# A change to a kernel

A Trainium2 kernel in raw Bass for eight cores. Each change is traced through the code before it is run; then its result is given, and at the end why.

## The inputs

From the reference program:

~~~python
D_MODEL = 1024
BATCH = 8
SEQ = 2048
DEPTH = 1
CHUNK = 64
HEAD_DIM = 64
D_FF = 2816
EPS = 1e-6
NEG_INF = -1e30
H_A = 8
KV_A = 2
G_A = H_A // KV_A
WINDOW_A = 128
BACK_A = WINDOW_A // CHUNK
H_B = 8
BACK_B = 8
REL_CLIP = 128
N_REL = 2 * REL_CLIP + 1
QA = H_A * HEAD_DIM
KVA = KV_A * HEAD_DIM
QB = H_B * HEAD_DIM
D_IN = QA + 2 * KVA + 3 * QB
SPLITS = (QA, QA + KVA, QA + 2 * KVA, QA + 2 * KVA + QB, QA + 2 * KVA + 2 * QB)
D_MIX = QA + QB
N_MOD = 9
kernel_name = "hybrid_chunk_causal_swa_sink_relbias_macaron"
def setup_inputs(seed: int = 0) -> dict:
    key = jax.random.key(seed)
    ks = jax.random.split(key, 32)
    f32 = jnp.float32
    def w(k, shape, fan_in, mult=1.0):
        return jax.random.normal(k, shape, f32) * (mult * fan_in ** -0.5)
    def gain(k, n):
        return 1.0 + 0.05 * jax.random.normal(k, (DEPTH, n), f32)
    def bias(k, n):
        return 0.02 * jax.random.normal(k, (DEPTH, n), f32)
    return {
        "x": jax.random.normal(ks[0], (BATCH, SEQ, D_MODEL), f32),
        "c": jax.random.normal(ks[1], (BATCH, D_MODEL), f32),
        "w_ada": w(ks[2], (DEPTH, D_MODEL, N_MOD * D_MODEL), D_MODEL, 0.3),
        "b_ada": bias(ks[3], N_MOD * D_MODEL),
        "g_pre_ffn1": gain(ks[4], D_MODEL),
        "w_gate1": w(ks[5], (DEPTH, D_MODEL, D_FF), D_MODEL),
        "w_up1": w(ks[6], (DEPTH, D_MODEL, D_FF), D_MODEL),
        "w_down1": w(ks[7], (DEPTH, D_FF, D_MODEL), D_FF),
        "g_post_ffn1": gain(ks[8], D_MODEL),
        "g_pre_mix": gain(ks[9], D_MODEL),
        "w_in": w(ks[10], (DEPTH, D_MODEL, D_IN), D_MODEL),
        "b_in": bias(ks[11], D_IN),
        "sinks_a": jax.random.normal(ks[12], (DEPTH, H_A), f32),
        "rel_bias_b": 0.5 * jax.random.normal(ks[13], (DEPTH, H_B, N_REL), f32),
        "g_grp_a": gain(ks[14], QA),
        "g_grp_b": gain(ks[15], QB),
        "w_out": w(ks[16], (DEPTH, D_MIX, D_MODEL), D_MIX),
        "b_out": bias(ks[17], D_MODEL),
        "g_post_mix": gain(ks[18], D_MODEL),
        "g_pre_ffn2": gain(ks[19], D_MODEL),
        "w_gate2": w(ks[20], (DEPTH, D_MODEL, D_FF), D_MODEL),
        "w_up2": w(ks[21], (DEPTH, D_MODEL, D_FF), D_MODEL),
        "w_down2": w(ks[22], (DEPTH, D_FF, D_MODEL), D_FF),
        "g_post_ffn2": gain(ks[23], D_MODEL),
    }
~~~

## The kernel

This version passes the check below. Parts that the changes do not touch are left out, as marked.

~~~python
import numpy as np
from contextlib import ExitStack
import concourse.bass as bass
import concourse.mybir as mybir
from concourse.bass_utils import run_bass_kernel_spmd
F32 = mybir.dt.float32
BF16 = mybir.dt.bfloat16
AF = mybir.ActivationFunctionType
ALU = mybir.AluOpType
D = 1024
SEQ = 2048
DFF = 2816
NJ = DFF // 128
TPH = 8
NSLOT = 3
NFIRST = 7
# ... lines 17 to 22 stand in the diff
        self.cnt = {}
        self.last_w = {}
        self.readers = {}
# ... lines 26 to 31 stand in the diff
        if cur:
            self.reg_prev[region] = dict(cur)
            self.reg_cur[region] = {}
    def _need(self, eng, ev, needs):
        key, val = ev
        if self.known[eng].get(key, 0) >= val:
# ... lines 38 to 44 stand in the diff
            ev = self.last_w.get(r)
            if ev is not None:
                if eng == 'pe' and ev[0] == own:
                    continue
                self._need(eng, ev, needs)
        strict = eng != 'pe'
        for w in writes:
            ev = self.last_w.get(w)
# ... lines 53 to 84 left out
    idx = []
# ... lines 86 to 91 left out
    return np.array(idx, dtype=np.int64)
# ... lines 93 to 100 left out
    for ko, koff in enumerate((-1, 0)):
# ... lines 102 to 114 left out
def build_nc(stage=3, dbg=False):
    nc = bass.Bass("TRN2", target_bir_lowering=False)
    def din(name, shape, dt=F32):
        return nc.dram_tensor(name, list(shape), dt, kind="ExternalInput")
# ... lines 119 to 140 left out
    def sb(name, shape, dt):
        return es.enter_context(nc.sbuf_tensor(name, list(shape), dt))
    X = sb("X", [128, TPH, D], F32)
    HT = sb("HT", [128, 8, 1024], BF16)
    R1 = sb("R1", [128, 11264], F32)
    R2 = sb("R2", [128, 11264], F32)
# ... lines 147 to 151 left out
    GG = sb("GG", [128, 1024], F32)
# ... lines 153 to 155 left out
    XH = sb("XH", [128, 2, 1024], F32)
# ... lines 157 to 170 left out
    ST = sb("ST", [128, 128], F32)
    BHL = sb("BHL", [128, 1664], BF16)
    ONES = sb("ONES", [128, 128], BF16)
    PSALL = es.enter_context(nc.psum_tensor("psall", [128, 8, 512], F32))
# ... lines 175 to 193 left out
    QAT = R2b[:, 0:4096].rearrange("p (g t) -> p g t", t=1024)
    QBT = R2b[:, 4096:8192].rearrange("p (g t) -> p g t", t=1024)
    KBT = R2b[:, 8192:12288].rearrange("p (g t) -> p g t", t=1024)
    KAT = R2b[:, 12288:13312]
    VA = R2b[:, 13312:14352].rearrange("p (t e) -> p t e", e=130)
    VB = R2b[:, 14352:18512].rearrange("p (t e) -> p t e", e=520)
    NPT = 6
# ... lines 201 to 203 left out
    S = Sched()
# ... lines 205 to 212 left out
    ring_state = {'issued': 0, 'cycle': 0}
# ... lines 214 to 234 left out
    def ring_keys(i):
        assert ring_state['issued'] > i, (i, ring_state)
        return [("ring", ring_slot[i])] + slot_keys(ring_slot[i])
    def ring_release(i):
        ring_free[ring_slot[i]] = True
        ring_pump()
# ... lines 241 to 252 left out
    def plan_half(hf):
        plan = {}
        def add(tag, item, slot=None):
            plan[tag] = len(ring_items)
            ring_items.append(item)
            if slot is None:
                slot = ring_state['cycle']
                ring_state['cycle'] = (slot + 1) % NSLOT
            ring_slot.append(slot)
        def ada(i, hh, slot=None):
            add(("ada", i, hh), full(wada_d[2 * i + hh]), slot)
        for g in range(11):
            if hf == 0 and g in (8, 9):
                for n in ((0, 1) if g == 8 else (2, 3, 4, 5)):
                    ada(2 + n // 2, n % 2, 8 + n % 2)
            add(("gu", 0, g), full(wgu_d[0][g]), g if hf == 0 and 3 <= g < 8 else None)
# ... lines 269 to 275 stand in the diff
            add(("gu", 1, g), full(wgu_d[1][g]))
        for g in range(NFIRST):
            add(("gu", 1, g + 11), full(wgu_d[1][g]))
        if hf == 0:
            for n in range(4):
                r = (TPH + 2 * n) * 128
                add(("xp", n), xpair(x_d[r:r + 256, :].rearrange("(a p) d -> p a d", p=128)))
        return plan
    plans = [plan_half(0), plan_half(1)]
    def ps_key(i):
        return ("ps", i)
    def dma_sp(out, in_, writes, reads=(), ch=None, regions=()):
        S.op('sp', lambda e: e.dma_start(out=out, in_=in_), reads=reads, writes=writes,
             dma=ch, regions=regions)
    def x_load(t, r0, reads=()):
# ... lines 291 to 297 left out
        for n, (i, hh) in enumerate(((1, 0), (1, 1), (0, 0), (0, 1))):
# ... lines 299 to 337 left out
        for i, (dst, src, key) in enumerate(((MASK, maskB_d, ("qbp", 1)),
                                             (EB[:].rearrange("p a h q -> p (a h q)"), rbT_d, ("eb",)),
                                             (EA[:].rearrange("p a h q -> p (a h q)"), biasA_d, ("ea",)))):
# ... lines 341 to 347 left out
        bank = 7
        def fn(e):
            ins = None
            for cc in range(4):
                for k in range(8):
                    ins = e.matmul(PS[bank][:, cc:cc + 1], lhsT=lhs[:, k, cc * 128:(cc + 1) * 128],
                                   rhs=SC[:, k:k + 1], start=(k == 0), stop=(k == 7))
            return ins
# ... lines 356 to 361 left out
        idx = plans[0][("ada", i, hh)]
# ... lines 363 to 381 left out
    XBUF = [(XHB[:, 0, 0:1024], [("xh", 0)]), (XHB[:, 1, 0:1024], [("xh", 1)]),
            (YB[:], [("yb", 0), ("yb", 1)]), (SG1B, [("sg", 1)])]
    def rstd_act(c, c3):
        c2 = newst(1)
        S.op('act', lambda e: e.activation(out=ST[:, c2:c2 + 1], in_=ST[:, c:c + 1], func=AF.Sqrt, bias=EPSC[:, 0:1], scale=1.0),
             reads=[("st", c), ("epsc",)], writes=[("st", c2)])
        S.op('dve', lambda e: e.reciprocal(out=ST[:, c3:c3 + 1], in_=ST[:, c2:c2 + 1]),
             reads=[("st", c2)], writes=[("st", c3)])
    def rstd(c, c3, n=1):
# ... lines 391 to 397 stand in the diff
        front_scale(src, keys, xb, front_square(src, keys, root or rstd))
    def front_square(src, keys, root=rstd):
# ... lines 400 to 422 stand in the diff
        def fn(e):
            ins = None
            for k in range(8):
                bk, c0 = where(k)
# ... lines 427 to 433 stand in the diff
                     [("HT", t, k)], bk != bank)
    def start_block(s):
        for t in range(4):
            src, skeys = XBUF[t]
            front(X[:, t, :], [("X", t)], t, rstd_act)
            def fn(e, t=t, src=src):
                ins = None
                for k in range(8):
                    ins = e.transpose(out=PSB[:, k // 2, (k % 2) * 512 + t * 128:(k % 2) * 512 + (t + 1) * 128],
                                      in_=src[:, k * 128:(k + 1) * 128], identity=IDENTB[:])
                return ins
            S.op('pe', fn, reads=skeys + [("identb",)], writes=[ps_key(b) for b in range(4)])
    def start_block_evac(s):
        for k in range(8):
            mod_evac(s, k, HT[:, k, 0:512], PSB[:, k // 2, (k % 2) * 512:(k % 2) * 512 + 512], ps_key(k // 2),
# ... lines 449 to 471 stand in the diff
            if hf == 0:
                x_load(t, (TPH + t) * 128)
    def gu_order(n):
        o = [(g, jj, 0) for g in range(n) for jj in range(2)] + [(g, jj, 1) for g in range(n) for jj in range(2)]
        return o + [(g, jj, tb) for g in range(n, 11) for jj in range(2) for tb in range(2)]
# ... lines 477 to 479 left out
    def gu_phase(hf, f, order, hooks, after_g, wd_at):
        plan = plans[hf]
# ... lines 482 to 488 left out
        last = {}
        for i, (g, jj, tb) in enumerate(order):
            last[g] = i
        for i, (g, jj, tb) in enumerate(order):
# ... lines 493 to 501 left out
            def fn(e, rb=rb, jj=jj, tb=tb, bG=bG, bU=bU):
                ins = None
                for k in range(8):
                    e.matmul(PS[bG][:], lhsT=rb[:, k, jj * 128:(jj + 1) * 128],
                             rhs=HT[:, k, tb * 512:(tb + 1) * 512], start=(k == 0), stop=(k == 7))
                for k in range(8):
                    ins = e.matmul(PS[bU][:], lhsT=rb[:, k, 256 + jj * 128:256 + (jj + 1) * 128],
                                   rhs=HT[:, k, tb * 512:(tb + 1) * 512], start=(k == 0), stop=(k == 7))
                return ins
# ... lines 511 to 531 left out
                        def fn(e, t=t, hh=hh, bk=bk, g=g):
                            ins = None
                            for j in (2 * g, 2 * g + 1):
                                ins = e.matmul(PS[bk][:], lhsT=AT[:, t // 4, j, (t % 4) * 128:(t % 4 + 1) * 128],
                                               rhs=WD[:, j, hh * 512:(hh + 1) * 512], start=(j == 0), stop=(j == NJ - 1))
                            return ins
# ... lines 538 to 540 left out
                def fn(e, t=t, hh=hh, bk=bk):
                    ins = None
                    for j in range(NJ):
                        ins = e.matmul(PS[bk][:], lhsT=AT[:, t // 4, j, (t % 4) * 128:(t % 4 + 1) * 128],
                                       rhs=WD[:, j, hh * 512:(hh + 1) * 512], start=(j == 0), stop=(j == NJ - 1))
                    return ins
# ... lines 547 to 551 left out
    def mixer(hf):
        plan = plans[hf]
# ... lines 554 to 568 left out
        def proj_T(tag, g, dst3, gi, bcol, name, tb, bank):
            idx = plan[tag]
            slot = ring_slot[idx]
            def fn(e):
                ins = None
                for k in range(8):
                    ins = e.matmul(PS[bank][:], lhsT=RING[:, slot, k, g * 128:(g + 1) * 128],
# ... lines 576 to 582 stand in the diff
            idx = plan[tag]
            slot = ring_slot[idx]
            def fn(e):
                for k in range(8):
                    e.matmul(PS[bank][:], lhsT=HT[:, k, t * 128:(t + 1) * 128], rhs=RING[:, slot, k, 0:512],
# ... lines 588 to 594 stand in the diff
        def proj_VA(tag, t, bank):
            idx = plan[tag]
            slot = ring_slot[idx]
            def fn(e):
                for k in range(8):
                    e.matmul(PS[bank][:, 0:128], lhsT=HT[:, k, t * 128:(t + 1) * 128],
# ... lines 601 to 607 stand in the diff
        for v in (R2b[:, 18512:21584], QPX[:]):
            S.op('pool', (lambda e, v=v: e.memset(v, 0.0)), writes=[("qap", 0), ("qap", 1), ("qbp", 0), ("qbp", 1)],
                 regions=("R2",))
        S.op('pool', lambda e: e.memset(VA.rearrange("p t (h e) -> p t h e", e=65)[:, :, :, 64:65], 1.0),
             writes=[("vaones",)], regions=("R2",))
# ... lines 613 to 625 stand in the diff
                if tag == ("win", 1) and g == 2:
# ... lines 627 to 650 stand in the diff
                    ins = e.matmul(PS[bank][:], lhsT=RING[:, slot, k, part * 256 + jj * 128:part * 256 + (jj + 1) * 128],
# ... lines 652 to 658 stand in the diff
                S.op('dve', lambda e: e.scalar_tensor_tensor(out=SG[:, 1, :], in0=SG[:, 1, :], scalar=1.0, in1=PS[bank][:],
                                                             op0=ALU.add, op1=ALU.mult),
                     reads=[("sg", 1), ps_key(bank)], writes=[("sg", 1)])
            else:
                S.op('dve', lambda e: e.scalar_tensor_tensor(out=AT[:, 0, j, :], in0=SG[:, 1, :], scalar=0.5,
                                                             in1=PS[bank][:], op0=ALU.mult, op1=ALU.mult),
# ... lines 665 to 700 stand in the diff
            koA = [ko for ko in (-1, 0) if M + ko >= 0]
            koB = [ko for ko in (-4, -3, -2, -1, 0) if M + ko >= 0]
            lst = [("A", kv, ko) for kv in range(2) for ko in koA] + [("B", quad, ko) for ko in koB for quad in range(2)]
            for x, (kind, a, ko) in enumerate(lst):
                units.append((m, kind, a, ko, x, len(lst)))
        NU = len(units)
        SBANKS = (0, 1, 5)
        tyB = {0: 0, -1: 1, -2: 2, -3: 2, -4: 3}
        def kv_src(m, koff):
            mk = m + koff
            if mk >= 0:
                ka = KAT[:, mk * 128:(mk + 1) * 128]
                kb = lambda j: KBT[:, j, mk * 128:(mk + 1) * 128]
                kk = [("KAT", None, mk // 4)], [("KBT", j, mk // 4) for j in range(4)], [("VA", mk), ("vaones",)], [("VB", mk), ("vbones",)]
# ... lines 715 to 718 left out
            return ka, kb, VAP[:, pk, :], VBP[:, pk, :], [[("kvp", i)] for i in range(4)]
        def pads(m):
            qb_ = m % 2
            tl = slice(m * 128, (m + 1) * 128)
            qbv = QBP[qb_].rearrange("p (j r) q -> p j r q", r=2)
# ... lines 724 to 732 stand in the diff
            qb_ = m % 2
            sb_ = SBANKS[u % 3]
            pi = u % NPT
            if kind == "A":
                def fn(e):
                    e.matmul(PS[sb_][:], lhsT=IDENTB[:], rhs=EA[:, ko + 1, a * 4:(a + 1) * 4, :].rearrange("p h q -> p (h q)"),
                             start=True, stop=False)
                    return e.matmul(PS[sb_][:], lhsT=ka, rhs=QAP[qb_][:, a, :, :].rearrange("p g q -> p (g q)"),
                                    start=False, stop=True)
                rd = kk[0] + [("qap", qb_), ("ea",), ("identb",)]
            else:
                def fn(e):
                    ins = e.matmul(PS[sb_][:], lhsT=IDENTB[:],
                                   rhs=EB[:, tyB[ko], a * 4:(a + 1) * 4, :].rearrange("p h q -> p (h q)"),
                                   start=True, stop=False)
                    for jj in range(2):
                        j = a * 2 + jj
                        ins = e.matmul(PS[sb_][:, jj * 256:(jj + 1) * 256], lhsT=kb(j),
                                       rhs=QBP[qb_][:, 2 * j:2 * j + 2, :].rearrange("p h q -> p (h q)"),
# ... lines 752 to 758 stand in the diff
                pads(m + 1)
        started = set()
        def oslot(i, m):
            bank = 2 + i // 7
            first = (m, bank) not in started
            started.add((m, bank))
            return bank, (i % 7) * 65, first
        def pv_unit(u):
            m, kind, a, ko, x, n = units[u]
            ka, kb, va, vb, kk = kv_src(m, ko)
            pi = u % NPT
            slots = [oslot((8 if kind == "B" else 0) + 4 * a + i, m) for i in range(4)]
            def fn(e):
                ins = None
                for i in range(4):
                    bk, c, st_ = slots[i]
                    rhs = va[:, a * 65:(a + 1) * 65] if kind == "A" else vb[:, (4 * a + i) * 65:(4 * a + i + 1) * 65]
                    ins = e.matmul(PS[bk][:, c:c + 65], lhsT=PT[pi][:, i * 128:(i + 1) * 128], rhs=rhs, start=st_,
# ... lines 777 to 783 stand in the diff
            c = newst(16)
            stk = lambda c0, n: [("st", c0 + i) for i in range(n)]
            packs = ((2, 0, 7), (3, 7, 7), (4, 14, 2))
            for bk_, i0, nh in packs:
# ... lines 788 to 806 stand in the diff
            for grp in range(2):
# ... lines 808 to 814 stand in the diff
        def o_scale(m, v):
            yb = m % 2
            c5 = v["o"]
            for grp in range(2):
                S.op('dve', (lambda e, grp=grp: e.tensor_scalar(out=YB[:, grp * 512:(grp + 1) * 512],
# ... lines 820 to 840 stand in the diff
                def fn2(e, hh=hh):
                    for k in range(8):
                        e.matmul(PS[6 + hh][:], lhsT=HT[:, k, m * 128:(m + 1) * 128], rhs=WOUT[:, hh, k, :],
                                 start=(k == 0), stop=False)
# ... lines 845 to 977 stand in the diff
        load_gg(2)
        o = [(g, jj, 1) for g in range(NFIRST, NFIRST + 3) for jj in range(2)]
        o += [(10, jj, tb) for jj in range(2) for tb in range(2)]
        return o + [(g + 11, jj, 1) for g in range(NFIRST) for jj in range(2)]
    def save_kv():
        for i, (dst, src, keys) in enumerate((
                (KAP[:], KAT[:, 512:1024], [("KAT", None, 1)]),
                (KBP[:], KBT[:, :, 512:1024], [("KBT", j, 1) for j in range(4)]),
                (VAP[:], VA[:, 4:8, :], [("VA", t) for t in range(4, 8)] + [("vaones",)]),
                (VBP[:], VB[:, 4:8, :], [("VB", t) for t in range(4, 8)] + [("vbones",)]))):
            dma_sp(dst, src, [("kvp", i)], reads=keys, ch=("kv", i), regions=("R2",))
# ... lines 989 to 1044 left out
    for n, (i, hh) in enumerate(((1, 0), (1, 1), (0, 0), (0, 1))):
        ada_mm(ADAB[n][0], [("adab", n)] + ADAB[n][1], i, hh)
        if n == 1:
            make_gmod(0)
    ring_free[8] = ring_free[9] = True
    ring_pump()
    start_block_evac(0)
    first_tiles()
# ... lines 1053 to 1059 stand in the diff
        rest = mixer(hf)
        gu_phase(hf, 1, rest, {}, {}, wd_late)
        down_final(hf)
        if hf == 0:
            load_gg(0)
    sem_keys = sorted(S.cnt.keys(), key=str)
# ... lines 1066 to 1068 left out
    def run_engine(e, name):
        for needs, fn, key, inc in S.ops[name]:
# ... lines 1071 to 1073 left out
            ins.then_inc(sems[key], inc)
# ... lines 1075 to 1107 left out
        idx = np.clip(q_ - s_ - koff * 128, -128, 128) + 128
# ... lines 1109 to 1149 left out
~~~

## The check

Each version is built for the chip and then run in the instruction-level simulator with its race detector on. The run must end, and the outputs must be finite and agree with the reference within bounds. A version can fail by a data race, a semaphore race, a deadlock, NaN or inf, wrong values, a read of memory that it has not written, or a refusal by the build. The simulator fills memory that was never written with NaN and refuses most reads of bytes that still belong to an earlier tile.

## Change 1, to the kernel above

~~~diff
--- before.py
+++ after.py
@@ -17,6 +17,8 @@
 EPS = 1e-6
 NEGM = -30000.0
 ENGS = ('pe', 'act', 'dve', 'pool', 'sp')
+EST = {'pe': 0.2, 'act': 0.62, 'dve': 0.68, 'pool': 0.6, 'sp': 0.1}
+LAT = 0.2
 class Sched:
     def __init__(self):
         self.ops = {e: [] for e in ENGS}
@@ -26,6 +28,40 @@
         self.known = {e: {} for e in ENGS}
         self.reg_prev = {}
         self.reg_cur = {}
+        self.restart()
+    def restart(self):
+        self.t = {e: 0.0 for e in ENGS}
+        self.tdma = 0.0
+        self.tw = {}
+        self.tr = {}
+    def avail(self, eng, reads, writes):
+        t = 0.0
+        for k in list(reads) + list(writes):
+            e, f = self.tw.get(k, (eng, 0.0))
+            t = max(t, f + (0.0 if e == eng else LAT))
+        for k in writes:
+            for e, f in self.tr.get(k, {}).items():
+                t = max(t, f + (0.0 if e == eng else LAT))
+        return t
+    def model(self, eng, reads, writes, dma, cost):
+        t0 = max(self.t[eng], self.avail(eng, reads, writes))
+        if dma is None:
+            end = t0 + (EST[eng] if cost is None else cost)
+            self.t[eng] = end
+        else:
+            self.t[eng] = t0 + 0.6
+            if eng == 'pool':
+                self.tdma = max(self.tdma, t0) + (6.0 if cost is None else cost)
+                end = self.tdma + 2.0
+            else:
+                end = t0 + 4.0
+            eng = 'dma'
+        for k in writes:
+            self.tw[k] = (eng, end)
+            self.tr[k] = {}
+        for k in reads:
+            d = self.tr.setdefault(k, {})
+            d[eng] = max(d.get(eng, 0.0), end)
     def phase(self, region):
         prev = self.reg_prev.setdefault(region, {})
         cur = self.reg_cur.setdefault(region, {})
@@ -38,7 +74,8 @@
             return
         if needs.get(key, 0) < val:
             needs[key] = val
-    def op(self, eng, fn, reads=(), writes=(), dma=None, regions=()):
+    def op(self, eng, fn, reads=(), writes=(), dma=None, regions=(), cost=None):
+        self.model(eng, reads, writes, dma, cost)
         needs = {}
         own = ('E', eng)
         for r in reads:
@@ -269,7 +306,7 @@
         if hf == 0:
             for n in range(8):
                 ada(5 + n // 2, n % 2)
-        for tag, i in ((("win", 3, 0), 3), (("win", 4, 0), 4), (("win", 0), 0), (("win", 1), 1), (("win", 2), 2),
+        for tag, i in ((("win", 4, 0), 4), (("win", 3, 0), 3), (("win", 0), 0), (("win", 1), 1), (("win", 2), 2),
                        (("win", 4, 1), 4), (("win", 3, 1), 3)):
             add(tag, part256(win4_d) if i == 4 else full(win_d[i]))
         for g in range(11):
@@ -391,7 +428,7 @@
         k0 = [("st", c + i) for i in range(n)]
         k1 = [("st", c3 + i) for i in range(n)]
         S.op('pool', lambda e: e.tensor_scalar(out=ST[:, c3:c3 + n], in0=ST[:, c:c + n], scalar1=EPS, scalar2=None, op0=ALU.add),
-             reads=k0, writes=k1)
+             reads=k0, writes=k1, cost=0.35)
         S.op('pool', lambda e: e.tensor_tensor(out=ST[:, c3:c3 + n], in0=ST[:, c3:c3 + n], in1=NHALF[:, 0:n], op=ALU.pow),
              reads=k1 + [("nhalf",)], writes=k1)
     def front(src, keys, xb, root=None):
@@ -400,23 +437,23 @@
         c = newst(1)
         c3 = newst(1)
         S.op('act', lambda e: e.activation(out=JNK[:], in_=src, func=AF.Square, scale=1.0 / 32, accum_out=ST[:, c:c + 1]),
-             reads=keys, writes=[("sg", 0), ("st", c)])
+             reads=keys, writes=[("sg", 0), ("st", c)], cost=1.25)
         root(c, c3)
         return c3
     def front_scale(src, keys, xb, c3):
         dst, dkeys = XBUF[xb]
         S.op('dve', lambda e: e.tensor_scalar(out=dst, in0=src, scalar1=ST[:, c3:c3 + 1], scalar2=None, op0=ALU.mult),
-             reads=keys + [("st", c3)], writes=dkeys)
+             reads=keys + [("st", c3)], writes=dkeys, cost=0.7)
     def mod_evac(s, k, dst, psrc, pkey, wkeys, on_act):
         rd = [pkey, ("gmod", s), ("modt", 3 * s, 0), ("modt", 3 * s, 1)]
         sh = MODT[:, 3 * s * 8 + k:3 * s * 8 + k + 1]
         if on_act:
             S.op('act', lambda e: e.activation(out=dst, in_=psrc, func=AF.Identity, bias=sh, scale=GMOD[:, s, k:k + 1]),
-                 reads=rd, writes=wkeys)
+                 reads=rd, writes=wkeys, cost=0.38)
         else:
             S.op('dve', lambda e: e.tensor_scalar(out=dst, in0=psrc, scalar1=GMOD[:, s, k:k + 1], scalar2=sh,
                                                   op0=ALU.mult, op1=ALU.add),
-                 reads=rd, writes=wkeys)
+                 reads=rd, writes=wkeys, cost=0.28)
     def back(s, t, xb, bank, split=True):
         src, skeys = XBUF[xb]
         where = lambda k: (bank + 1, (k - 4) * 128) if split and k >= 4 else (bank, k * 128)
@@ -427,7 +464,7 @@
                 ins = e.transpose(out=PSB[:, bk, c0:c0 + 128], in_=src[:, k * 128:(k + 1) * 128],
                                   identity=IDENTB[:])
             return ins
-        S.op('pe', fn, reads=skeys + [("identb",)], writes=[ps_key(bank)] + ([ps_key(bank + 1)] if split else []))
+        S.op('pe', fn, reads=skeys + [("identb",)], writes=[ps_key(bank)] + ([ps_key(bank + 1)] if split else []), cost=0.65)
         for k in range(8):
             bk, c0 = where(k)
             mod_evac(s, k, HT[:, k, t * 128:(t + 1) * 128], PSB[:, bk, c0:c0 + 128], ps_key(bk),
@@ -449,23 +486,28 @@
                      [("HT", t, k) for t in range(4)], (k // 2) % 2 == 1)
     def postnorm_residual(t, b0, b1, final, hf):
         assert b1 == b0 + 1
-        post_add(t, b0, b1, final, hf, post_square(b0, b1))
+        c, c3 = post_square(b0, b1)
+        post_gate(t, b0, b1, c)
+        post_add(t, final, hf, c3)
     def post_square(b0, b1):
         c = newst(1)
         c3 = newst(1)
         S.op('act', lambda e: e.activation(out=JNK.rearrange("p (a b) -> p a b", a=2), in_=PSALL[:, b0:b0 + 2, :],
                                            func=AF.Square, scale=1.0 / 32, accum_out=ST[:, c:c + 1]),
-             reads=[ps_key(b0), ps_key(b1)], writes=[("sg", 0), ("st", c)])
+             reads=[ps_key(b0), ps_key(b1)], writes=[("sg", 0), ("st", c)], cost=1.25)
         rstd(c, c3)
-        return c3
-    def post_add(t, b0, b1, final, hf, c3):
+        return c, c3
+    def post_gate(t, b0, b1, c):
+        xb = t % 2
+        S.op('dve', lambda e: e.tensor_tensor(
+            out=XH[:, xb, :].rearrange("p (a b) -> p a b", a=2), in0=PSALL[:, b0:b0 + 2, :],
+            in1=GG[:].rearrange("p (a b) -> p a b", a=2), op=ALU.mult),
+            reads=[ps_key(b0), ps_key(b1), ("gg",), ("st", c)], writes=[("xh", xb)], cost=1.25)
+    def post_add(t, final, hf, c3):
         xb = t % 2
         S.op('dve', lambda e: e.scalar_tensor_tensor(
-            out=XH[:, xb, :].rearrange("p (a b) -> p a b", a=2), in0=PSALL[:, b0:b0 + 2, :], scalar=ST[:, c3:c3 + 1],
-            in1=GG[:].rearrange("p (a b) -> p a b", a=2), op0=ALU.mult, op1=ALU.mult),
-            reads=[ps_key(b0), ps_key(b1), ("st", c3), ("gg",)], writes=[("xh", xb)])
-        S.op('dve', lambda e: e.tensor_tensor(out=X[:, t, :], in0=X[:, t, :], in1=XH[:, xb, :], op=ALU.add),
-             reads=[("X", t), ("xh", xb)], writes=[("X", t)])
+            out=X[:, t, :], in0=XH[:, xb, :], scalar=ST[:, c3:c3 + 1], in1=X[:, t, :], op0=ALU.mult, op1=ALU.add),
+            reads=[("X", t), ("xh", xb), ("st", c3)], writes=[("X", t)], cost=1.25)
         if final:
             r0 = (hf * TPH + t) * 128
             dma_sp(out_d[r0:r0 + 128, :], X[:, t, :], writes=[], reads=[("X", t)], ch=("o", t))
@@ -576,7 +618,7 @@
                                    rhs=HT[:, k, tb * 512:(tb + 1) * 512], start=(k == 0), stop=(k == 7))
                 return ins
             S.op('pe', fn, reads=ring_keys(idx) + [("HT", tb * 4 + tt, k) for tt in range(4) for k in range(8)],
-                 writes=[ps_key(bank)])
+                 writes=[ps_key(bank)], cost=1.73)
             dst = dst3[:, gi, tb * 512:(tb + 1) * 512] if gi is not None else dst3[:, tb * 512:(tb + 1) * 512]
             evac_T(dst, bank, bcol, (name, gi, tb))
         def proj_V(tag, t, bank):
@@ -588,7 +630,7 @@
                              start=(k == 0), stop=False)
                 return e.matmul(PS[bank][:], lhsT=ONES[:, :], rhs=BHL[:, 0:512], start=False, stop=True)
             S.op('pe', fn, reads=ring_keys(idx) + [("HT", t, k) for k in range(8)] + [("ones",), ("bhi",), ("blo",)],
-                 writes=[ps_key(bank)])
+                 writes=[ps_key(bank)], cost=1.95)
             S.op('act', lambda e: e.copy(out=VB[:, t, :].rearrange("p (h e) -> p h e", e=65)[:, :, 0:64],
                                          in_=PS[bank][:].rearrange("p (h d) -> p h d", d=64)),
                  reads=[ps_key(bank)], writes=[("VB", t)], regions=("R2",))
@@ -601,7 +643,7 @@
                              rhs=RING[:, slot, k, 128:256], start=(k == 0), stop=False)
                 return e.matmul(PS[bank][:, 0:128], lhsT=ONES[:, :], rhs=BHL[:, 512:640], start=False, stop=True)
             S.op('pe', fn, reads=ring_keys(idx) + [("HT", t, k) for k in range(8)] + [("ones",), ("bhi",), ("blo",)],
-                 writes=[ps_key(bank)])
+                 writes=[ps_key(bank)], cost=0.6)
             S.op('dve', lambda e: e.tensor_copy(out=VA[:, t, :].rearrange("p (h e) -> p h e", e=65)[:, :, 0:64],
                                                 in_=PS[bank][:, 0:128].rearrange("p (h d) -> p h d", d=64)),
                  reads=[ps_key(bank)], writes=[("VA", t)], regions=("R2",))
@@ -613,13 +655,13 @@
         S.op('pool', lambda e: e.memset(VB.rearrange("p t (h e) -> p t h e", e=65)[:, :, :, 64:65], 1.0),
              writes=[("vbones",)], regions=("R2",))
         trio = ((("win", 0), QAT, 48, "QAT"), (("win", 1), QBT, 52, "QBT"), (("win", 2), KBT, 56, "KBT"))
-        for t in range(4):
-            proj_V(("win", 3, 0), t, t)
-        ring_release(plan[("win", 3, 0)])
         proj_T(("win", 4, 0), 0, KAT, None, 60, "KAT", 0, 0)
         for t in range(4):
-            proj_VA(("win", 4, 0), t, 1 + t % 3)
+            proj_VA(("win", 4, 0), t, (1, 6, 7, 0)[t])
         ring_release(plan[("win", 4, 0)])
+        for t in range(4):
+            proj_V(("win", 3, 0), t, (1, 6, 7, 0)[t])
+        ring_release(plan[("win", 3, 0)])
         n = 0
         for tag, dst3, b0, name in trio:
             for g in range(4):
@@ -627,24 +669,15 @@
                     back(1, 7, 1, 4)
                 proj_T(tag, g, dst3, g, b0 + g, name, 0, n % 4)
                 n += 1
+        S.restart()
         for hh in range(2):
             S.op('pool', (lambda e, hh=hh: e.dma_start(out=WOUT[:, hh, :, :], in_=wout_d[hh])),
                  writes=[("wo", hh)], dma=("wo", hh), regions=("R1hi",))
-        gb = [1]
-        def nb():
-            gb[0] ^= 1
-            return 6 + gb[0]
-        late = []
-        def cb():
-            if not late:
-                return nb()
-            late.append(late.pop(0))
-            return late[-1]
-        def gu_chunk(g, jj, part):
+        cbanks = [6, 7]
+        def gu_chunk(g, jj, part, bank):
             idx = plan[("gu", 1, g)]
             slot = ring_slot[idx]
             j = g * 2 + jj
-            bank = cb()
             def fn(e):
                 ins = None
                 for k in range(8):
@@ -652,7 +685,7 @@
                                    rhs=HT[:, k, 0:512], start=(k == 0), stop=(k == 7))
                 return ins
             S.op('pe', fn, reads=ring_keys(idx) + [("HT", tt, k) for tt in range(4) for k in range(8)],
-                 writes=[ps_key(bank)])
+                 writes=[ps_key(bank)], cost=1.73)
             if part == 0:
                 S.op('act', lambda e: e.activation(out=SG[:, 1, :], in_=PS[bank][:], func=AF.Tanh, scale=0.5),
                      reads=[ps_key(bank)], writes=[("sg", 1)])
@@ -665,36 +698,28 @@
                      reads=[("sg", 1), ps_key(bank)], writes=[("AT", j, 0)], regions=("R1lo",))
                 if jj == 1 and g < NFIRST:
                     ring_release(idx)
+        def ht_keys(ts):
+            return [("HT", t, k) for t in ts for k in range(8)]
         early = []
         for tag, dst3, b0, name in trio:
             for g in range(4):
-                early.append(lambda tag=tag, dst3=dst3, b0=b0, name=name, g=g:
-                             proj_T(tag, g, dst3, g, b0 + g, name, 1, nb()))
-            early.append((lambda tag=tag: ring_release(plan[tag]), None))
-        early.append(lambda: proj_T(("win", 4, 1), 0, KAT, None, 60, "KAT", 1, nb()))
+                early.append((plan[tag], ht_keys(range(4, 8)), lambda bank, tag=tag, dst3=dst3, b0=b0, name=name, g=g:
+                              proj_T(tag, g, dst3, g, b0 + g, name, 1, bank)))
+            early.append((None, None, lambda tag=tag: ring_release(plan[tag])))
+        early.append((plan[("win", 4, 1)], ht_keys(range(4, 8)),
+                      lambda bank: proj_T(("win", 4, 1), 0, KAT, None, 60, "KAT", 1, bank)))
         for t in range(4, TPH):
-            early.append(lambda t=t: proj_VA(("win", 4, 1), t, nb()))
-        early.append((lambda: ring_release(plan[("win", 4, 1)]), None))
-        early.append(lambda: proj_V(("win", 3, 1), 4, nb()))
-        mid = [(lambda t=t: proj_V(("win", 3, 1), t, nb())) for t in range(5, TPH)]
-        mid.append((lambda: ring_release(plan[("win", 3, 1)]), None))
-        gus = [(lambda: S.phase("R1lo"), None)]
+            early.append((plan[("win", 4, 1)], ht_keys([t]), lambda bank, t=t: proj_VA(("win", 4, 1), t, bank)))
+        early.append((None, None, lambda: ring_release(plan[("win", 4, 1)])))
+        early.append((plan[("win", 3, 1)], ht_keys([4]), lambda bank: proj_V(("win", 3, 1), 4, bank)))
+        mid = [(plan[("win", 3, 1)], ht_keys([t]), lambda bank, t=t: proj_V(("win", 3, 1), t, bank)) for t in range(5, TPH)]
+        mid.append((None, None, lambda: ring_release(plan[("win", 3, 1)])))
+        gus = [(None, None, lambda: S.phase("R1lo"))]
         for g in range(NFIRST + 3):
             for jj in range(2):
                 for part in range(2):
-                    gus.append(lambda g=g, jj=jj, part=part: gu_chunk(g, jj, part))
-        count = lambda lst: sum(1 for c in lst if not isinstance(c, tuple))
-        def run_chunks(lst, n):
-            done = 0
-            while lst:
-                if isinstance(lst[0], tuple):
-                    lst.pop(0)[0]()
-                    continue
-                if done >= n:
-                    return done
-                lst.pop(0)()
-                done += 1
-            return done
+                    gus.append((plan[("gu", 1, g)], ht_keys(range(4)),
+                                lambda bank, g=g, jj=jj, part=part: gu_chunk(g, jj, part, bank)))
         units = []
         for m in range(TPH):
             M = hf * TPH + m
@@ -724,9 +749,18 @@
             for r in range(2):
                 rows = slice(r * 64, r * 64 + 64)
                 S.op('dve', (lambda e, r=r, rows=rows: e.tensor_copy(out=QAP[qb_][rows, r, :, :], in_=QAT[rows, :, tl])),
-                     reads=[("QAT", g, m // 4) for g in range(4)], writes=[("qap", qb_)], regions=("R2",))
+                     reads=[("QAT", g, m // 4) for g in range(4)], writes=[("qap", qb_)], regions=("R2",), cost=0.27)
                 S.op('dve', (lambda e, r=r, rows=rows: e.tensor_copy(out=qbv[rows, :, r, :], in_=QBT[rows, :, tl])),
-                     reads=[("QBT", g, m // 4) for g in range(4)], writes=[("qbp", qb_)], regions=("R2",))
+                     reads=[("QBT", g, m // 4) for g in range(4)], writes=[("qbp", qb_)], regions=("R2",), cost=0.27)
+        def s_deps(u):
+            m, kind, a, ko, x, n = units[u]
+            kk = kv_src(m, ko)[4]
+            return kk[0 if kind == "A" else 1] + [("qap" if kind == "A" else "qbp", m % 2)], [ps_key(SBANKS[u % 3])]
+        def pv_deps(u):
+            m, kind, a, ko, x, n = units[u]
+            kk = kv_src(m, ko)[4]
+            h0 = (8 if kind == "B" else 0) + 4 * a
+            return kk[2 if kind == "A" else 3] + [("pt", u % NPT)], [ps_key(2 + i // 7) for i in (h0, h0 + 3)]
         def s_unit(u):
             m, kind, a, ko, x, n = units[u]
             ka, kb, va, vb, kk = kv_src(m, ko)
@@ -752,7 +786,7 @@
                                        start=False, stop=(jj == 1))
                     return ins
                 rd = kk[1] + [("qbp", qb_), ("eb",), ("identb",)]
-            S.op('pe', fn, reads=rd, writes=[ps_key(sb_)], regions=("R2",))
+            S.op('pe', fn, reads=rd, writes=[ps_key(sb_)], regions=("R2",), cost=0.45)
             S.op('act', lambda e: e.activation(out=PT[pi], in_=PS[sb_][:], func=AF.Exp, scale=0.125),
                  reads=[ps_key(sb_)], writes=[("pt", pi)], regions=("R1hi",))
             if x == n // 2 and m + 1 < TPH and m != 3:
@@ -777,7 +811,7 @@
                                    stop=False, skip_group_check=True)
                 return ins
             S.op('pe', fn, reads=[("pt", pi)] + kk[2 if kind == "A" else 3], writes=[ps_key(b) for b in sorted(set(s_[0] for s_ in slots))],
-                 regions=("R1hi", "R2"))
+                 regions=("R1hi", "R2"), cost=0.44)
             return x == n - 1
         def finalize(m):
             yb = m % 2
@@ -788,19 +822,19 @@
                 ov = PS[bk_][:, 0:nh * 65].rearrange("p (h e) -> p h e", e=65)
                 S.op('dve', (lambda e, ov=ov, i0=i0, nh=nh: e.tensor_copy(
                     out=ST[:, c + i0:c + i0 + nh], in_=ov[:, :, 64:65].rearrange("p h e -> p (h e)"))),
-                    reads=[ps_key(bk_)], writes=stk(c + i0, nh))
+                    reads=[ps_key(bk_)], writes=stk(c + i0, nh), cost=0.18)
             S.op('dve', lambda e: e.tensor_tensor(out=ST[:, c:c + 8], in0=ST[:, c:c + 8], in1=EXPS[:, 0:8], op=ALU.add),
-                 reads=stk(c, 8) + [("exps",)], writes=stk(c, 8))
+                 reads=stk(c, 8) + [("exps",)], writes=stk(c, 8), cost=0.18)
             c2 = newst(16)
             S.op('dve', lambda e: e.reciprocal(out=ST[:, c2:c2 + 16], in_=ST[:, c:c + 16]),
-                 reads=stk(c, 16), writes=stk(c2, 16))
+                 reads=stk(c, 16), writes=stk(c2, 16), cost=0.26)
             for bk_, i0, nh in packs:
                 ov = PS[bk_][:, 0:nh * 65].rearrange("p (h e) -> p h e", e=65)
                 dst = XH[:, yb, i0 * 64:(i0 + nh) * 64].rearrange("p (h d) -> p h d", d=64)
                 S.op('dve', (lambda e, ov=ov, dst=dst, i0=i0, nh=nh: e.tensor_tensor(
                     out=dst, in0=ov[:, :, 0:64],
                     in1=ST[:, c2 + i0:c2 + i0 + nh].unsqueeze(2).broadcast_to([128, nh, 64]), op=ALU.mult)),
-                    reads=[ps_key(bk_)] + stk(c2 + i0, nh), writes=[("xh", yb)])
+                    reads=[ps_key(bk_)] + stk(c2 + i0, nh), writes=[("xh", yb)], cost=0.68 if nh == 7 else 0.25)
         def o_norm(m, v):
             yb = m % 2
             c3 = newst(2)
@@ -808,7 +842,7 @@
                 S.op('act', (lambda e, grp=grp: e.activation(out=JNK[:, 0:512], in_=XH[:, yb, grp * 512:(grp + 1) * 512],
                                                              func=AF.Square, scale=512.0 ** -0.5,
                                                              accum_out=ST[:, c3 + grp:c3 + grp + 1])),
-                     reads=[("xh", yb)], writes=[("sg", 0), ("st", c3 + grp)])
+                     reads=[("xh", yb)], writes=[("sg", 0), ("st", c3 + grp)], cost=0.85)
             c5 = newst(2)
             rstd(c3, c5, 2)
             v["o"] = c5
@@ -820,21 +854,20 @@
                                                                 in0=XH[:, yb, grp * 512:(grp + 1) * 512],
                                                                 scalar1=ST[:, c5 + grp:c5 + grp + 1], scalar2=None,
                                                                 op0=ALU.mult)),
-                     reads=[("xh", yb), ("st", c5 + grp)], writes=[("yb", grp)])
-        def tail_a(m):
-            bank = nb()
+                     reads=[("xh", yb), ("st", c5 + grp)], writes=[("yb", grp)], cost=0.5)
+        def tail_a(m, bank):
             def fn(e):
                 ins = None
                 for k in range(8):
                     ins = e.transpose(out=PSB[:, bank, k * 128:(k + 1) * 128],
                                       in_=YB[:, k * 128:(k + 1) * 128], identity=IDENTB[:])
                 return ins
-            S.op('pe', fn, reads=[("yb", 0), ("yb", 1), ("identb",)], writes=[ps_key(bank)])
+            S.op('pe', fn, reads=[("yb", 0), ("yb", 1), ("identb",)], writes=[ps_key(bank)], cost=0.65)
             S.op('dve', lambda e: e.tensor_tensor(
                 out=HT[:, :, m * 128:(m + 1) * 128],
                 in0=PSB[:, bank, :].rearrange("p (k t) -> p k t", t=128),
                 in1=COLB[:, 61:69].unsqueeze(2).broadcast_to([128, 8, 128]), op=ALU.mult),
-                reads=[ps_key(bank), ("colb",)], writes=[("HT", m, kk) for kk in range(8)])
+                reads=[ps_key(bank), ("colb",)], writes=[("HT", m, kk) for kk in range(8)], cost=1.25)
         def tail_b(m):
             hold[0] = True
             for hh in range(2):
@@ -845,133 +878,138 @@
                     return e.matmul(PS[6 + hh][:], lhsT=ONES[:, :], rhs=BHL[:, 640 + hh * 512:640 + (hh + 1) * 512],
                                     start=False, stop=True)
                 S.op('pe', fn2, reads=[("wo", hh)] + [("HT", m, k) for k in range(8)] + [("ones",), ("bhi",), ("blo",)],
-                     writes=[ps_key(6 + hh)], regions=("R1hi",))
+                     writes=[ps_key(6 + hh)], regions=("R1hi",), cost=1.95)
         def back2(m):
-            gb[0] = 1
             back(2, m, m % 2, 6)
         chains = {}
         hold = [False]
-        vt = [0.0]
+        late = [False]
+        wdq = [0]
+        ready = set()
+        def first_free(banks):
+            return min(banks, key=lambda b: S.avail('pe', [], [ps_key(b)]))
         def chain(m):
             v = {}
+            stk = lambda: [("st", v["o"] + i) for i in range(2)]
+            fx = [("X", m)]
+            xh = [("xh", m % 2)]
+            bb = [ps_key(6), ps_key(7)]
             def sq():
-                v["p"] = post_square(6, 7)
-            def post():
+                v["q"], v["p"] = post_square(6, 7)
+            def gate():
+                post_gate(m, 6, 7, v["q"])
                 hold[0] = False
-                post_add(m, 6, 7, False, hf, v["p"])
             def fsq():
-                v["f"] = front_square(X[:, m, :], [("X", m)])
-            steps = [(2.5, 0, False, lambda: o_norm(m, v)), (2.5, 0, False, lambda: o_scale(m, v)),
-                     (1.0, 0.6, True, lambda: tail_a(m)), (1.8, 3.9, True, lambda: tail_b(m)), (0.5, 0, False, sq),
-                     (2.5, 0, False, post), (3.0, 0, False, fsq),
-                     (2.5, 0, False, lambda: front_scale(X[:, m, :], [("X", m)], m % 2, v["f"])),
-                     (1.2, 0.6, True, lambda: back2(m))]
-            chains[m] = [steps, vt[0] + steps[0][0]]
+                v["f"] = front_square(X[:, m, :], fx)
+            chains[m] = [
+                ('act', lambda: (xh, [("sg", 0)]), lambda: o_norm(m, v)),
+                ('dve', lambda: (stk(), [("yb", 0), ("yb", 1)]), lambda: o_scale(m, v)),
+                ('pe', lambda: ([("yb", 0), ("yb", 1)], [ps_key(first_free((6, 7)))]), lambda: tail_a(m, first_free((6, 7)))),
+                ('pe', lambda: ([("HT", m, 0)], bb), lambda: tail_b(m)),
+                ('act', lambda: (bb, [("sg", 0)]), sq),
+                ('dve', lambda: (bb + [("st", v["q"])], xh), gate),
+                ('dve', lambda: ([("st", v["p"])] + xh, fx), lambda: post_add(m, False, hf, v["p"])),
+                ('act', lambda: (fx, [("sg", 0)]), fsq),
+                ('dve', lambda: ([("st", v["f"])], xh), lambda: front_scale(X[:, m, :], fx, m % 2, v["f"])),
+                ('pe', lambda: (xh, bb), lambda: back2(m))]
+        def can_run(m):
+            steps = chains[m]
+            if steps[0][0] == 'pe' and hold[0]:
+                return False
+            return m - 1 not in chains or len(chains[m - 1]) <= len(steps) - 2
         def run_step(m):
-            steps = chains[m][0]
-            dt, cost, bank, fn = steps.pop(0)
-            if bank:
-                assert not hold[0]
-            fn()
-            vt[0] += cost
-            if steps:
-                chains[m][1] = vt[0] + steps[0][0]
-            else:
+            chains[m].pop(0)[2]()
+            if not chains[m]:
                 del chains[m]
-                ready[m] = vt[0]
-        def can_run(m):
-            steps = chains[m][0]
-            if steps[0][2] and hold[0]:
-                return False
-            return m - 1 not in chains or len(chains[m - 1][0]) <= len(steps) - 2
-        def run_due(force=None):
+                ready.add(m)
+        def step_time(m):
+            eng, deps, fn = chains[m][0]
+            return S.avail(eng, *deps())
+        def run_due():
             for m in sorted(chains):
-                while m in chains and vt[0] >= chains[m][1] and can_run(m):
+                while m in chains and can_run(m) and chains[m][0][0] != 'pe':
+                    if step_time(m) > max(S.t[chains[m][0][0]], S.t['pe']) + 0.05:
+                        break
                     run_step(m)
-            if force is not None:
-                while any(m <= force for m in chains):
-                    todo = [m for m in sorted(chains) if can_run(m)]
-                    run_step(todo[0])
+        def source(u):
+            for lst, ok in ((early, True), (mid, True), (gus, 3 in ready)):
+                if not ok:
+                    return None
+                while lst and lst[0][0] is None:
+                    lst.pop(0)[2]()
+                if lst:
+                    return lst
+            return None
         def chunk(lst):
-            if hold[0] and not late:
-                return 0
-            n = run_chunks(lst, 1)
-            vt[0] += 1.72 * n
-            if late:
-                wdq[0] += n
+            idx, keys, fn = lst.pop(0)
+            fn(first_free(cbanks))
+            while lst and lst[0][0] is None:
+                lst.pop(0)[2]()
+            if late[0]:
+                wdq[0] += 1
                 if wdq[0] % 2 == 0 and wdq[0] <= 16:
                     wd_piece(1, wdq[0] // 2 - 1)
-            return n
-        wdq = [0]
-        ready = {}
+        def finish_until(mm):
+            while any(m <= mm for m in chains):
+                run_step([m for m in sorted(chains) if can_run(m)][0])
         pend = []
         first = {}
         for x, un in enumerate(units):
             first.setdefault(un[0], x)
-        n1 = count(early)
-        n2 = count(mid)
-        ngu = 4 * NFIRST - 4
-        done = [0, 0, 0]
-        boost = [0]
-        wd_done = [False]
         pads(0)
+        pads4 = False
+        saved = False
         u = 0
-        gstart = None
         while u < NU or pend or chains:
+            run_due()
             m = units[u][0] if u < NU else TPH
-            if u < NU:
-                if m == 4 and u == first[4]:
-                    while early:
-                        if not chunk(early):
-                            vt[0] += 1.0
-                        run_due()
-                    pads(4)
-                if m == 5 and u == first[5]:
-                    while mid:
-                        if not chunk(mid):
-                            vt[0] += 1.0
-                        run_due()
-                s_unit(u)
-                pend.append(u)
-                vt[0] += 0.45
-            if m < 4:
-                while done[0] < n1 * (u + 1) / first[4] and chunk(early):
-                    done[0] += 1
-            elif m == 4:
-                while done[1] < n2 * (u + 1 - first[4]) / (first[5] - first[4]) and chunk(mid):
-                    done[1] += 1
-            elif 3 in ready:
-                if gstart is None:
-                    gstart = u
-                want = ngu * (u + 1 - gstart) / (NU - gstart) if u < NU else done[2] + 1
-                while done[2] < want and chunk(gus):
-                    done[2] += 1
-            keep = 0 if u >= NU else (5 if boost[0] > 0 else 3)
-            boost[0] -= 1
-            while len(pend) > keep:
-                w = pend.pop(0)
-                last = pv_unit(w)
-                vt[0] += 0.25
-                if last:
-                    mm = units[w][0]
-                    run_due(mm - 2)
-                    finalize(mm)
-                    chain(mm)
-                    boost[0] = 4
-                    break
-            if u >= NU and not pend and not wd_done[0]:
-                wd_done[0] = True
-                late.extend((0, 1, 5, 2, 3, 4))
+            if hf == 0 and not saved and not early and not mid:
+                saved = True
+                save_kv()
+            if not pads4 and not early and u >= first[3]:
+                pads4 = True
+                pads(4)
+            if u >= NU and not pend and not late[0]:
+                late[0] = True
                 S.phase("R2")
-            if u == NU:
-                vt[0] += 0.3
-            run_due()
-            if hf == 0 and m == 5 and u == first[5]:
-                save_kv()
-            if u < NU:
+                cbanks[:] = [0, 1, 5, 2, 3, 4]
+            cand = []
+            for c in sorted(chains):
+                if can_run(c) and chains[c][0][0] == 'pe':
+                    cand.append((step_time(c), 0, lambda c=c: run_step(c)))
+            if pend:
+                def pv():
+                    w = pend.pop(0)
+                    if pv_unit(w):
+                        mm = units[w][0]
+                        finish_until(mm - 2)
+                        finalize(mm)
+                        chain(mm)
+                cand.append((S.avail('pe', *pv_deps(pend[0])), 1, pv))
+            blocked = (m == 4 and early) or (m == 5 and (early or mid))
+            if u < NU and len(pend) < NPT and not blocked:
+                def su():
+                    s_unit(u)
+                    pend.append(u)
+                cand.append((S.avail('pe', *s_deps(u)), 2, su))
+            lst = source(u)
+            if lst and (late[0] or not hold[0]) and ring_state['issued'] > lst[0][0]:
+                t = S.avail('pe', ring_keys(lst[0][0]) + lst[0][1], [ps_key(first_free(cbanks))])
+                few = lst is gus and len(gus) <= 16 and u < NU
+                cand.append((t + (0.8 if few else 0.0), 3, lambda: chunk(lst)))
+            if not cand:
+                todo = [c for c in sorted(chains) if can_run(c)]
+                run_step(min(todo, key=step_time))
+                continue
+            now = S.t['pe'] + 0.1
+            go = min(cand, key=lambda c: (max(c[0], now), c[1]))
+            go[2]()
+            if go[1] == 2:
                 u += 1
-        while chunk(gus):
-            pass
+        lst = source(u)
+        while lst:
+            chunk(lst)
+            lst = source(u)
         for q in range(wdq[0] // 2, 8):
             wd_piece(1, q)
         S.phase("R1hi")
@@ -1053,7 +1091,7 @@
     for hf in range(2):
         if hf == 0:
             gu_phase(0, 0, gu_order(7), hooks_first(), {10: [load_tables]},
-                     {6: [10], 7: [0, 1, 2], 8: [3, 4, 5, 6], 9: [7, 8, 9]})
+                     {5: [10, 0], 6: [1, 2, 3], 7: [4, 5, 6, 7], 8: [8, 9]})
         else:
             gu_phase(1, 0, gu_order(2), {1: [lambda: back(0, 7, 3, 6)]}, {}, wd_plain)
         down_mix(hf)
~~~

### Trace

1. Hunks in order.
- `EST`, `LAT`, `restart`, `avail`, `model`, `cost=`: a build-time timing model; no instruction, no semaphore.
- `plan_half`: ring items ("win",4,0) and ("win",3,0) swap.
- `post_square` returns `c, c3`; new `post_gate` (PSUM b0,b1 × GG → XH); `post_add` becomes (XH × rstd) + X → X.
- `proj_T/V/VA`: costs only.
- Mixer opening: KAT, VA first, then VB; banks (1,6,7,0).
- `S.restart()`; `nb/cb` replaced by `cbanks`, `first_free`.
- `early/mid/gus` become triples (ring index, keys, fn).
- `s_deps`, `pv_deps`: model only.
- `tail_a(m, bank)`; `back2` loses `gb`.
- `chain`: ten steps; `hold` dropped after `gate`.
- Main loop: greedy choice among chain, pv, score and chunk; `pads(4)`, `save_kv`, `S.phase("R2")` get new triggers.
- `wd_at` for half 0 moves pieces one group earlier.

2. Sched. `model` writes only `t, tdma, tw, tr`; `restart` leaves `last_w`, `readers`, `known` alone. Waits still come from keys in emission order. So faults can come from emission order, undeclared keys, regions, or build-time Python errors.

3. `post_gate`/`post_add`. Value: (PS·GG)·rstd + X, the same product as before. `post_gate` has one PSUM input; legal. Can it collide with the Square on ACT, which reads the same banks? The Trainium skill, PSUM page, states that two engines reading one bank and quadrant collide. Formerly `("st", c3)` ordered it; now `reads=[..., ("st", c)]`, which the Square writes through `accum_out`, orders it. `post_add` reads `("xh", xb)` written by the DVE op before; the read loop skips own-engine waits only `if eng == 'pe'`, so DVE waits on itself.

4. Ring order. The plan order now matches use order 4, 3, 0, 1, 2. With `NSLOT = 3`, items win0, win1, win2 are held until `early` releases them. Item win1 takes win4,0's slot, win2 takes win3,0's slot; both are released before the trio loop, so the `ring_keys` assert holds. Banks: `proj_T` 0, VA 1,6,7,0, V 1,6,7,0; every PE write declares `ps_key(bank)` and each evacuation reads it.

5. Banks 6, 7 under `hold`. `tail_b` sets `hold`; steps sq and gate follow. Chunks need `late[0] or not hold[0]`; late chunks use [0,1,5,2,3,4]. PE chain steps are refused by `can_run` under hold, and `finish_until` goes through `can_run`. Can hold stall the build? Chain m runs `tail_b` at length 7, needing len(m−1) ≤ 5, i.e. gate(m−1) emitted. sq(m) at length 6 needs len(m−1) ≤ 4: `post_add(m−1)`, a DVE step, runs. gate(m) at length 5 needs ≤ 3: fsq(m−1), ACT, runs. No PE step of m−1 is required under hold, so `todo` is never empty. `tail_a`, `back2`, `gu_chunk` emit write and evacuation in one call.

6. XH, YB, SG. XH[m%2]: finalize(m), o_norm, o_scale, gate, post_add, front_scale, back2. `finish_until(mm - 2)` completes chain mm−2 before `finalize(mm)` rewrites that half. YB is shared: o_scale(m) at length 9 needs len(m−1) ≤ 7, so `tail_a(m−1)` is already emitted. JNK is keyed ("sg",0); the gu parts use ("sg",1), part 0 then part 1 in list order.

7. PT and score banks. `len(pend) < NPT`: at su with u, pend holds u−5..u−1 at most, so pv(u−6), the reader of PT[u%6], is emitted. Score bank u%3 is read by Exp in the same call. `su` and `pv` closures are called in the trip that makes them. The last pv of m calls `finalize(m)` before the first pv of m+1 restarts banks 2–4.

8. QAP/QBP. `pads(m+1)` at x = n//2 overwrites buffer (m+1)%2, last read by m−1's scores, all emitted. `pads(4)` needs `not early and u >= first[3]`: m=2's scores are emitted, QAT/QBT tb=1 written. It is tested before candidates, so it precedes the first score of m=4 once `blocked` clears.

9. K/V availability. m=4 needs KAT, KBT tb1, VA4, VB4: all in `early`. VB5–7 in `mid`; m=5 is blocked until empty. A chunk pops trailing `None` entries, so lists empty fully; `source` pops leading ones, so `lst[0][0]` is never `None` at the ring test. HT tiles 4–7 are overwritten by `tail_a(m≥4)`: chain 4 starts at the last pv of m=4. Is `mid` done then? It need not be, but `tail_a(4)` writes only tile 4 and `mid` reads tiles 5–7; chain 5 follows `mid`. HT 0–3 tb0 projections are all emitted before the loop. `gus` wait for `3 in ready`; `can_run` makes chains 0–2 end first.

10. `save_kv`. It now fires once `early` and `mid` are empty, with no lower bound on u. It writes ("kvp", i) only at hf = 0. At hf = 0, `koB` keeps `M + ko >= 0`, so mk ≥ 0 and KAP..VBP are not read in that half. Its reads are declared keys whose writers are emitted by then. It precedes `S.phase("R2")`, since m=5 is blocked until `mid` is empty and the check sits first in the trip.

11. R1lo phase. `S.phase("R1lo")` runs when `source` reaches `gus`; AT writes carry `regions=("R1lo",)`. Now gus may start at m=4 rather than m≥5. PT and WOUT are in R1hi. Formerly the same gate `3 in ready` applied.

12. Unbounded gus before `late`. 40 chunks; formerly at most 24 while `u < NU`. If all run early, g=7–9 need ring slots: g<7 release, so items 7,8,9 are issued and held, as before. `wd_piece(1, q)` runs only when late, after `S.phase("R2")`; leftovers are covered by `range(wdq[0] // 2, 8)`: wdq=5 gives pieces 0,1 then 2–7. Ring guard: win4,1 is issued on win0's release; gu 0 on win2's. With `early` nonempty its head is always issued, so blocking at m=4 has a candidate unless hold, which has runnable chain steps. The final `while lst` never meets hold, chains being empty.

13. ST columns. `newst` is left out; ST has 128 columns. Per tile allocations: 16+16+2+2+2+2 = 40 plus any in `rstd`. Long-lived values: `v["o"]`, `v["q"]`, `v["p"]`, `v["f"]`, each one or two steps long. Reuse needs about three finalizes in between; `finish_until(mm - 2)` caps it at one. A wrap stays below reach on the printed counts.

14. `wd_at`. Pieces 10, 0 after group 5, all eleven present once. `gu_order(7)` ends groups 0–6 in tb=1 order, group 5 at index 25. Ring slots 3–9 alias other memory; whether piece 10 or 0 overlaps slot 6 or 7 still in use depends on `wd_piece`, `slot_keys` and the use of `wd_at`, which are left out.

15. Weighing. No printed line yields a certain fault. The riskiest new access is `post_gate` reading banks beside the ACT Square, closed by `("st", c)`; next is bank 6/7 reuse, closed by `hold`. Open remain the earlier WD pieces (wrong values or a race if they alias live ring slots) and the ST wrap. The forecast is a pass.

Verdict before the run: it passes the check (chance of passing: 70 in 100).

### Result

The version passed the check.

## Why change 1 passed

A near version failed with a data race:

~~~text
PsumBankConflict: PSUM bank conflict (core 0): DVE READ(psall) and the earlier Activation READ(psall) both use PSUM bank 0, partitions 0-31, and nothing orders them: the earlier instruction is Activation instruction #83 and engine DVE is only synchronized with Activation instructions through #82.
Prior Instruction I-8903 : ACT Activation out=[dt.bfloat16@SG_set:[[2048, 128], [1, 1024]], dt.float32@ST_set+24:[[128, 128], [1, 1]]] in=[dt.float32@psall_set:[[4096, 128], [1, 1024]], 0, 0.03125, 0] func=ActivationFunctionType.Square  update:S[s72]++1
[cut]
~~~

From that version to this one (the hunks that bear on the fault; 4 others are left out):

~~~diff
--- before.py
+++ after.py
@@ -487,6 +487,6 @@
     def postnorm_residual(t, b0, b1, final, hf):
         assert b1 == b0 + 1
-        c3 = post_square(b0, b1)
-        post_gate(t, b0, b1)
+        c, c3 = post_square(b0, b1)
+        post_gate(t, b0, b1, c)
         post_add(t, final, hf, c3)
     def post_square(b0, b1):
@@ -497,11 +497,11 @@
              reads=[ps_key(b0), ps_key(b1)], writes=[("sg", 0), ("st", c)], cost=1.25)
         rstd(c, c3)
-        return c3
-    def post_gate(t, b0, b1):
+        return c, c3
+    def post_gate(t, b0, b1, c):
         xb = t % 2
         S.op('dve', lambda e: e.tensor_tensor(
             out=XH[:, xb, :].rearrange("p (a b) -> p a b", a=2), in0=PSALL[:, b0:b0 + 2, :],
             in1=GG[:].rearrange("p (a b) -> p a b", a=2), op=ALU.mult),
-            reads=[ps_key(b0), ps_key(b1), ("gg",)], writes=[("xh", xb)], cost=1.25)
+            reads=[ps_key(b0), ps_key(b1), ("gg",), ("st", c)], writes=[("xh", xb)], cost=1.25)
     def post_add(t, final, hf, c3):
         xb = t % 2
@@ -896,7 +896,7 @@
             bb = [ps_key(6), ps_key(7)]
             def sq():
-                v["p"] = post_square(6, 7)
+                v["q"], v["p"] = post_square(6, 7)
             def gate():
-                post_gate(m, 6, 7)
+                post_gate(m, 6, 7, v["q"])
                 hold[0] = False
             def fsq():
~~~

The weak point is the split of the old `post_add`. In the earlier kernel the DVE op that read the two PSUM banks took `ST[:, c3:c3 + 1]` as its scalar. Its `("st", c3)` key put it behind `rstd`, and so behind the ACT Square. The new `post_gate` needs no statistic. It and the Square both list `ps_key(b0), ps_key(b1)` as reads, and the read loop in `Sched.op` waits only on `last_w`, so one reader does not wait for another.

The deciding rule comes from the Trainium skill, PSUM page: two engines on one bank and quadrant at once collide, reads against reads included. The message states the same rule.

The line that keeps it right is `reads=[ps_key(b0), ps_key(b1), ("gg",), ("st", c)]`. The Square writes `("st", c)` through `accum_out`, so DVE waits on that ACT instruction.

The near version lacked the key. Its message names the Square, I-8903, Activation #83, with DVE synchronized only through #82. The DVE instruction is cut from the message. It is likely `post_gate`, reached through `postnorm_residual`, since the bank is 0 and the mixer chain uses banks 6 and 7. The chain has the same pair, closed by passing `v["q"]`. A run on the chip: not run.

The trace in hindsight. Step 3 decided it.

Step 5 is off by one:
- "len(m−1) ≤ 5, i.e. gate(m−1) emitted" is false. At length 5 gate is still pending; `hold` is what delays `tail_b(m)`.
- "≤ 4: `post_add(m−1)`" is false; ≤ 4 means gate emitted.
- "≤ 3: fsq(m−1)" is false; ≤ 3 means `post_add` emitted.

Its conclusion stands, as no PE step is needed under hold.

Step 1, "one group earlier": pieces 0, 3 and 7 move two groups. Step 1 also says that `S.phase("R2")` gets a new trigger; its condition, `u >= NU and not pend` taken once, is the same as before, and only its place in the trip and the flag's name change.

Steps 13 and 14 rested on left-out lines (`newst`, `wd_piece`, `slot_keys`). The pass settles the ST wrap and the earlier WD pieces for the simulator only.

To carry over. When a change drops the statistic operand from a DVE op that reads a PSUM bank which ACT also reads, check that some declared key still orders the two. A scheduler that orders reads only against writers does not keep two reading engines off one bank and quadrant.
